# A change to a kernel

A Trainium2 kernel in raw Bass. Each change is traced through the code before it is run; then its result is given, and at the end why.

## The inputs

From the reference program:

~~~python
D_MODEL = 1024
BATCH = 1
SEQ = 1024
DEPTH = 1
DEC_BATCH = 8
DEC_SEQ = 4
PAST_LEN = 8192
PAGE_SIZE = 128
GROUP_DIM = 64
W_A = 6 * GROUP_DIM
W_B = 4 * GROUP_DIM
W_C = 6 * GROUP_DIM
D_MIX = W_A + W_B + W_C
D_IN = 2 * W_A + W_B + 3 * W_C
CONV_A_WIDTH = 31
CONV_A_HIST = CONV_A_WIDTH - 1
POOL_WINDOWS = (2, 4, 8, 16)
POOL_GROUP = W_B // len(POOL_WINDOWS)
POOL_HIST = max(POOL_WINDOWS) - 1
CONV_C_WIDTH = 3
CONV_C_HIST = CONV_C_WIDTH - 1
N_EXPERT_GROUPS = 4
EXPERTS_PER_GROUP = 4
N_EXPERTS = N_EXPERT_GROUPS * EXPERTS_PER_GROUP
TOP_K = 2
D_EXPERT = 512
LN_EPS = 1e-5
DEEPNORM_ALPHA = (2 * DEPTH) ** 0.25
DEEPNORM_BETA = (8 * DEPTH) ** -0.25
kernel_name = 'hybrid_conv_pool_shortconv_hiermoe_step'
_drawn_inputs = setup_inputs
def setup_inputs(seed: int = 0) -> dict:
    key = jax.random.key(seed)
    ks = jax.random.split(key, 32)
    f = jnp.float32
    nrm = lambda k, shape, s: jax.random.normal(k, shape, f) * s
    L = DEPTH
    return {
        'x_prompt': nrm(ks[0], (BATCH, SEQ, D_MODEL), 1.0),
        'x_sample': nrm(ks[1], (DEC_BATCH, DEC_SEQ, D_MODEL), 1.0),
        'state_conv_a': nrm(ks[2], (L, DEC_BATCH, CONV_A_HIST, W_A), 0.5),
        'state_pool_b': nrm(ks[3], (L, DEC_BATCH, POOL_HIST, W_B), 1.0),
        'state_conv_c': nrm(ks[4], (L, DEC_BATCH, CONV_C_HIST, W_C), 0.5),
        'w_in': nrm(ks[5], (L, D_MODEL, D_IN), D_MODEL ** -0.5),
        'b_in': nrm(ks[6], (L, D_IN), 0.02),
        'conv_a_w': nrm(ks[7], (L, CONV_A_WIDTH, W_A), CONV_A_WIDTH ** -0.5),
        'conv_a_b': nrm(ks[8], (L, W_A), 0.02),
        'ln_a_g': 1.0 + nrm(ks[9], (L, W_A), 0.02),
        'ln_a_b': nrm(ks[10], (L, W_A), 0.02),
        'w_pool': nrm(ks[11], (L, len(POOL_WINDOWS), POOL_GROUP, POOL_GROUP), POOL_GROUP ** -0.5),
        'pool_scale': 1.0 + nrm(ks[12], (L, W_B), 0.1),
        'conv_c_w': nrm(ks[13], (L, CONV_C_WIDTH, W_C), CONV_C_WIDTH ** -0.5),
        'w_out': nrm(ks[14], (L, D_MIX, D_MODEL), DEEPNORM_BETA * D_MIX ** -0.5),
        'b_out': nrm(ks[15], (L, D_MODEL), 0.02),
        'ln1_g': 1.0 + nrm(ks[16], (L, D_MODEL), 0.02),
        'ln1_b': nrm(ks[17], (L, D_MODEL), 0.02),
        'w_router_group': nrm(ks[18], (L, D_MODEL, N_EXPERT_GROUPS), D_MODEL ** -0.5),
        'b_router_group': nrm(ks[19], (L, N_EXPERT_GROUPS), 0.01),
        'w_router_expert': nrm(ks[20], (L, D_MODEL, N_EXPERTS), D_MODEL ** -0.5),
        'b_router_expert': nrm(ks[21], (L, N_EXPERTS), 0.01),
        'w_gate': nrm(ks[22], (L, N_EXPERTS, D_MODEL, D_EXPERT), D_MODEL ** -0.5),
        'w_up': nrm(ks[23], (L, N_EXPERTS, D_MODEL, D_EXPERT), D_MODEL ** -0.5),
        'w_down': nrm(ks[24], (L, N_EXPERTS, D_EXPERT, D_MODEL), DEEPNORM_BETA * D_EXPERT ** -0.5),
        'ln2_g': 1.0 + nrm(ks[25], (L, D_MODEL), 0.02),
        'ln2_b': nrm(ks[26], (L, D_MODEL), 0.02),
    }
def setup_inputs(seed=0):
    import zlib
    import numpy as np
    out = dict(_drawn_inputs(seed))
    spreads = {}
    factors = {'conv_a_b': 4.577,
     'ln_a_g': 20.035,
     'ln_a_b': 41.254,
     'b_out': 11.719,
     'b_router_group': 22.072,
     'b_router_expert': 20.41,
     'ln2_g': 21.992,
     'ln2_b': 21.958,
     'pool_scale': 3.786,
     'state_conv_c': 2.714}
    for name, (base, spread) in spreads.items():
        noise = np.random.default_rng([zlib.crc32(name.encode()), seed]).standard_normal(out[name].shape)
        drawn = base * np.exp(spread * noise) if base else spread * noise
        out[name] = __import__('jax').numpy.asarray(drawn.astype(out[name].dtype))
    for name, factor in factors.items():
        out[name] = (out[name] * factor).astype(out[name].dtype)
    return out
~~~

## The kernel

This version passes the check below. Parts that the changes do not touch are left out, as marked.

~~~python
from contextlib import ExitStack
import concourse.bass as bass
from concourse import mybir
F32 = mybir.dt.float32
F32R = mybir.dt.float32r
BF16 = mybir.dt.bfloat16
I32 = mybir.dt.int32
U32 = mybir.dt.uint32
ALU = mybir.AluOpType
ACT = mybir.ActivationFunctionType
AX = mybir.AxisListType.X
ds = bass.ds
P = 128
D = 1024
SEQ, DECB, DECT = 1024, 8, 4
NS = DECB * DECT
TOK = SEQ + NS
KD = D // P
NT = (TOK + P - 1) // P
GRP = TOK // 3
LASTP = SEQ - 2 * GRP
WA, WB, WC = 384, 256, 384
CA, CB, CC = WA // P, WB // P, WC // P
D_IN = 2 * WA + WB + 3 * WC
NCH = D_IN // P
TAPS, HA = 31, 30
HB = 15
HC = 2
NG, EPG = 4, 4
NE = NG * EPG
F = 512
KF = F // P
EPS = 1e-5
ALPHA = 2.0 ** 0.25
MAXT = (2 * TOK + NE * (P - 1)) // P
NTAB = MAXT + 2
YT = MAXT + 1
BLK_VAL, BLK_GATE, BLK_U, BLK_BG, BLK_CG, BLK_H = 0, CA, 2 * CA, 2 * CA + CB, 2 * CA + CB + CC, 2 * CA + CB + 2 * CC
ORDER = ([b for c in range(CA) for b in (BLK_VAL + c, BLK_GATE + c)] + [BLK_U, BLK_U + 1]
         + [b for c in range(CC) for b in (BLK_CG + c, BLK_H + c)] + [BLK_BG + c for c in range(CC)])
LA, LAS = HA + SEQ, HA + DECT
EXTA = CA * (LA + DECB * LAS)
LB, LBS = HB + SEQ, HB + DECT
LC, LCS = HC + SEQ, HC + DECT
OFF_B = 2 * 2 * D
OFF_C = OFF_B + CB * (LB + DECB * LBS)
OFF_STAGE = OFF_C + CC * (LC + DECB * LCS)
OFF_BC = 4 * 2 * D
RAWW = OFF_BC + 3 * D
class Tally:
    def __init__(self, sem):
        self.sem, self.n = sem, 0
    def __call__(self, ins, by=1):
        ins.then_inc(self.sem, by)
        self.n = self.n + by
        return self.n
def build(nc, x_prompt, x_sample, st_a, st_b, st_c, w_in, b_in, conv_a_w, conv_a_b, ln_a_g, ln_a_b,
          w_pool, pool_scale, conv_c_w, w_out, b_out, ln1_g, ln1_b, w_rg, b_rg, w_re, b_re,
          w_gate, w_up, w_down, ln2_g, ln2_b, y_p, y_s, na_p, na_s, nb_p, nb_s, nc_p, nc_s):
    x1_dram = nc.dram_tensor("x1_rows", (TOK, D), F32).ap()
    y_dram = nc.dram_tensor("expert_rows", (YT * P, D), F32).ap()
    xp, xs = x_prompt[0], x_sample.rearrange("b t d -> (b t) d")
    yp, ys = y_p[0], y_s.rearrange("b t d -> (b t) d")
    with ExitStack() as ctx:
        def sb(name, shape, dt):
            return ctx.enter_context(nc.sbuf_tensor(name, shape, dt))
        sems = {}
        def S(name):
            if name not in sems:
                sems[name] = ctx.enter_context(nc.semaphore(name))
            return sems[name]
        BIG = sb("BIG", [P, 2 * KD * TOK], F32R)
        WD = sb("WD", [P, 2 * KF * D], F32R)
        TH = sb("TH", [P, 3 * D], F32R)
        RAW = sb("RAW", [P, RAWW], F32)
        MIX = sb("MIX", [P, KD * TOK], F32)
        F2 = sb("F2", [P, 4 * TOK], F32)
        C = sb("C", [P, 912], F32)
        TRI = sb("TRI", [P, 2, P], BF16)
        NTI = sb("NTI", [P, 2 * NE + 1], I32)
        PS = ctx.enter_context(nc.psum_tensor("PS", [P, 8, 512], F32))
        col = [0]
        def const(n):
            a = col[0]
            col[0] += n
            assert col[0] <= 912
            return C[:, a:a + n]
# ... lines 88 to 94 left out
        def pcol(block):
            return pcB[:, block:block + 1] if isinstance(block, int) else pcB[:, ds(block, 1)]
        COL_CB, COL_G, COL_B, COL_PS, COL_CW = NCH, NCH + 3, NCH + 6, NCH + 9, NCH + 11
# ... lines 98 to 104 left out
        def ext(off, chunks, length, slen):
            a = RAW[:, off:off + chunks * length].rearrange("p (c t) -> p c t", c=chunks)
            o = off + chunks * length
            b = RAW[:, o:o + chunks * DECB * slen].rearrange("p (c b t) -> p c b t", c=chunks, b=DECB)
            return a, b
        aP, aS = ext(0, CA, LA, LAS)
        bP, bS = ext(OFF_B, CB, LB, LBS)
        cP, cS = ext(OFF_C, CC, LC, LCS)
# ... lines 113 to 115 left out
        mix = MIX[:, :].rearrange("p (c t) -> p c t", c=KD)
# ... lines 117 to 123 left out
        def mx(n):
            a = moff[0]
            moff[0] += n
            assert moff[0] <= KD * TOK
            return MIX[:, a:a + n]
        def bank(b, n=512, rows=P):
            return PS[0:rows, b, 0:n]
        def rows_of(i):
            return P if i < NT - 1 else TOK - (NT - 1) * P
        rc = rcnt.rearrange("p (c t) -> p c t", c=CB)
        L = wpool[:, 0:NT * 20].rearrange("p (i c) -> p i c", i=NT)
# ... lines 135 to 156 left out
        carrier = mx(3)
        xg, yrow, hid = F2[:, 0:D], F2[:, TOK:TOK + D], F2[:, 2 * TOK:2 * TOK + F]
        x1c = [RAW[:, i * D:(i + 1) * D] for i in range(8)] + [RAW[:, OFF_BC:OFF_BC + D]]
        bc_g2, bc_b2 = RAW[:, OFF_BC + D:OFF_BC + 2 * D], RAW[:, OFF_BC + 2 * D:OFF_BC + 3 * D]
        yg = [MIX[:, i * D:(i + 1) * D] for i in range(4)] + [F2[:, i * TOK:i * TOK + D] for i in range(4)]
        out_a = RAW[:, OFF_STAGE:OFF_STAGE + 3 * WA].rearrange("p (s n) -> p s n", s=3)
        out_b = RAW[:, OFF_B:OFF_B + 3 * WB].rearrange("p (s n) -> p s n", s=3)
        out_ap, out_c = (RAW[:, OFF_B + 3 * WB + i * WA:OFF_B + 3 * WB + (i + 1) * WA] for i in range(2))
        out_cp = RAW[:, OFF_STAGE + 3 * WA:OFF_STAGE + 4 * WA]
        stdev = [F2[:, 2 * TOK + g * GRP:2 * TOK + (g + 1) * GRP] for g in range(3)]
        wsum_p = [mix[:, 5 + i] for i in range(2)]
        wsum_s = [RAW[:, OFF_STAGE + i * DECB * LBS:OFF_STAGE + (i + 1) * DECB * LBS]
                  .rearrange("p (b t) -> p b t", b=DECB) for i in range(2)]
        prods = [(mix[:, 5 + c], F2[:, TOK:2 * TOK], mix[:, 6 + c] if c < CC - 1 else gs) for c in range(CC)]
        PER_A, PER_B = P // LAS, P // LBS
        squares = [F2[:, q * TOK:(q + 1) * TOK].rearrange("p (c t) -> p c t", c=CA) for q in range(2)]
        vec_rows = MIX[:, 0:2 * P].rearrange("p (s n) -> p s n", s=2)
        hist_a = MIX[:, 2 * P:2 * P + 2 * WA].rearrange("p (s n) -> p s n", s=2)
        hist_b = MIX[:, 2 * P + 2 * WA:2 * P + 2 * WA + WB]
        hist_c = MIX[:, 2 * P + 2 * WA + WB:2 * P + 3 * WA + WB]
        jobs = ([(f"a{j}", "state_out_a", j + 1) for j in range(3)]
                + [(n, "state_out_bc", j + 2) for j, n in enumerate(("b01", "b2", "a3"))]
                + [(f"p{c}{g}", "pool_out", 3 * c + g + 1) for c in range(CB) for g in range(3)]
                + [(n, "state_out_bc", j + 5) for j, n in enumerate(("c0", "c1"))]
                + [(f"m{g}", "centred", 3 * (g + 1)) for g in range(3)]
                + [(f"v{g}", "stdev_a", g + 1) for g in range(3)])
        job_no = {name: j for j, (name, _, _) in enumerate(jobs)}
        MB = {name: 6 + j % 2 for j, (name, _, _) in enumerate(jobs)}
        def misc_ready(eng, name):
            eng.wait_ge(S("misc_done"), job_no[name] + 1)
        def taps(eng, c, n, w_of, bias, P_, S_, out, sem, base):
            for j in range(n):
                parts = [(out[:, ds(c, 1), h * 512:(h + 1) * 512],
                          P_[:, ds(c, 1), j + h * 512:j + (h + 1) * 512]) for h in range(2)]
                parts.append((out[:, ds(c, 1), SEQ:].rearrange("p a (b t) -> p (a b) t", b=DECB),
                              S_[:, ds(c, 1), :, j:j + DECT].rearrange("p a b t -> p (a b) t")))
                for h, (o, a) in enumerate(parts):
                    if j == 0 and bias is not None:
                        ins = eng.tensor_scalar(o, a, w_of(j), bias, ALU.mult, ALU.add)
                    elif j == 0:
                        ins = eng.tensor_scalar(o, a, w_of(j), None, ALU.mult)
                    else:
                        eng.wait_ge(sem, base + 3 * (j - 1) + h + 1)
                        ins = eng.scalar_tensor_tensor(o, a, w_of(j), o, ALU.mult, ALU.add)
                    ins.then_inc(sem, 1)
        N_U, N_C, N_BG = 2 * CA, 2 * CA + CB, 2 * CA + CB + 2 * CC
        LO_DVE, LO_POOL = (0, 2, 3, 4), (1, 5)
        def wait_lo(eng, e, u):
            if u in LO_DVE:
                eng.wait_ge(S("unit_lo_dve"), len(LO_DVE) * e + LO_DVE.index(u) + 1)
            else:
                eng.wait_ge(S("unit_lo_pool"), len(LO_POOL) * e + LO_POOL.index(u) + 1)
        def unit_parts(u):
            if u < 4:
                return wo[:, 0, 2 * u:2 * u + 2, :], wo[:, 1, 2 * u:2 * u + 2, :]
            return wd[:, 0, 2 * (u - 4):2 * (u - 3), :], wd[:, 1, 2 * (u - 4):2 * (u - 3), :]
        def unit_raw(u):
            return unit[u].rearrange("p (k n) -> p k n", k=2)
        def first_last(eng, e):
            return [eng.value_load(NTI[0:1, ds(e + h * NE, 1)], min_val=0, max_val=MAXT - 1) for h in range(2)]
        def expert_tiles(eng, tile):
            eng.wait_ge(S("counts_ready"), 3)
            def one(e, splits):
                first, last = first_last(eng, e)
                with eng.If(first < last):
                    with eng.Fori(first, last) as t:
                        tile(t, e, False)
                tile(last, e, splits)
            with eng.Fori(0, NE - 1) as e:
                one(e, True)
            one(NE - 1, False)
        def load_unit(sp, e, u):
            if u < 4:
                for h, w in enumerate((w_gate, w_up)):
                    src = w[0, ds(e, 1)].rearrange("a (p k) f -> p (a k) f", p=P)[:, 2 * u:2 * u + 2, :]
                    sp.dma_start(unit_raw(u)[:, :, h * F:(h + 1) * F], src).then_inc(S(f"unit_raw{u}"), 16)
            else:
                v = u - 4
                src = w_down[0, ds(e, 1), v * 2 * P:(v + 1) * 2 * P, :].rearrange("a (k p) n -> p (a k) n", p=P)
                sp.dma_start(unit_raw(u), src).then_inc(S(f"unit_raw{u}"), 16)
        block = ctx.enter_context(nc.Block())
        @block.sync
        def _(sp):
            def load_x(i):
                sp.dma_start(xrow[i][0:rows_of(i)], xs if i == NT - 1 else xp[i * P:(i + 1) * P, :]
                             ).then_inc(S(f"x_rows{i}"), 16)
            def load_w(n, q, block_):
                src = w_in[0, :, ds(block_ * P, P)].rearrange("(k p) m -> p k m", p=P)
                sp.dma_start(wraw[q].rearrange("p (k m) -> p k m", k=KD), src).then_inc(S(f"win_raw{q}"), 16)
# ... lines 246 to 249 left out
            def win_pair(n, b0, b1):
                for q, b in enumerate((b0, b1)):
                    sp.wait_ge(S("win_lo"), n + q - 1)
                    load_w(n + q, q, b)
            with sp.Fori(1, CA) as c:
# ... lines 255 to 258 left out
            win_pair(N_BG, BLK_BG, BLK_BG + 1)
            sp.wait_ge(S("win_lo"), N_BG + 1)
            load_w(N_BG + 2, 0, BLK_BG + 2)
            sp.wait_ge(S("state_out_a"), 3)
# ... lines 263 to 265 left out
            def load_wo(u):
                sp.dma_start(unit_raw(u), w_out[0, u * 2 * P:(u + 1) * 2 * P, :].rearrange("(k p) n -> p k n", p=P)
                             ).then_inc(S(f"wo_raw{u}"), 16)
            def load_t(i):
                sp.dma_start(trow[(i + 2) % 3][0:rows_of(i)], xs if i == NT - 1 else xp[i * P:(i + 1) * P, :]
                             ).then_inc(S(f"x_again{i % 3}"), 16)
# ... lines 272 to 284 left out
            sp.dma_start(nc_p[0, 0], out_cp[0:HC, :]).then_inc(S("state_stored_bc"), 16)
            sp.wait_ge(S("tap_products"), CC)
            sp.wait_ge(S("state_stored_bc"), 16 * (2 * DECB + 3))
            load_wo(2)
            load_wo(3)
            sp.wait_ge(S("win_lo"), NCH)
            sp.wait_ge(S("state_stored_a"), 16 * DECB)
            for dst, src in ((bc_bo, b_out), (bc_g1, ln1_g), (bc_b1, ln1_b)):
                sp.dma_start(dst, src[0:1, :].to_broadcast((P, D))).then_inc(S("ln1_rows"), 16)
            misc_ready(sp, "v2")
            sp.wait_ge(S("ln_a_norm"), 9)
            load_t(0)
            load_t(1)
            load_t(2)
            for i in range(NT):
                sp.wait_ge(S("x1_ready"), i + 1)
                M = rows_of(i)
                sp.dma_start(x1_dram[i * P:i * P + M, :], trow[(i + 2) % 3][0:M]).then_inc(S("x1_stored"), 16)
                if i + 3 < NT:
                    sp.wait_ge(S("x1_stored"), 16 * (i + 1))
                    sp.wait_ge(S("x1_turned"), i + 1)
                    load_t(i + 3)
# ... lines 307 to 323 left out
            for i in range(NT):
                M = rows_of(i)
# ... lines 326 to 334 left out
        def _(pool):
            own = Tally(S("pool_setup"))
            def then(ins):
                pool.wait_ge(own.sem, own(ins))
# ... lines 339 to 360 left out
            pool.dma_start(brt[:, NG:], b_re[0:1, :].to_broadcast((P, NE))).then_inc(S("router_in"), 16)
            def win_lo(n, q):
                pool.wait_ge(S("win_hi"), n + 1)
                pool.tensor_tensor(win[:, q, 1], wraw[q].rearrange("p (k m) -> p k m", k=KD),
                                   win[:, q, 0].bitcast(F32), ALU.subtract).then_inc(S("win_lo"), 1)
            def gate_mul(m, n, P_, S_, c, hist):
                pool.wait_ge(S("projected"), n)
                pool.wait_ge(S("history_in"), 4)
                p_, s_ = P_[:, ds(c, 1), hist:hist + SEQ], S_[:, ds(c, 1), :, hist:hist + DECT]
                pool.tensor_tensor(p_, p_, gs[:, 0:SEQ].rearrange("p (a t) -> p a t", a=1), ALU.mult
                                   ).then_inc(S("gate_mul"), 1)
                pool.tensor_tensor(s_, s_, gs[:, SEQ:].rearrange("p (a b t) -> p a b t", a=1, b=DECB), ALU.mult
                                   ).then_inc(S("gate_mul"), 1)
# ... lines 374 to 381 left out
            def window_sum(c, i):
                lo, step = 2 ** (i + 1) - 1, 2 ** i
                a = bP[:, c] if i == 0 else t[(i - 1) % 2]
                b = bS[:, c] if i == 0 else u[(i - 1) % 2]
                if i > 0:
                    pool.wait_ge(sums.sem, sums.n)
                sums(pool.tensor_tensor(t[i % 2][:, lo:LB], a[:, lo:LB], a[:, lo - step:LB - step], ALU.add))
                sums(pool.tensor_tensor(u[i % 2][:, :, lo:LBS], b[:, :, lo:LBS], b[:, :, lo - step:LBS - step],
                                        ALU.add))
            def minus_token(c):
                pool.wait_ge(sums.sem, sums.n)
                m = mix[:, CA + c]
                for h in range(2):
                    r = slice(64 * h, 64 * h + 64)
                    if c + h > 0:
                        pool.wait_ge(S("pool_head"), 2 * c + h)
                    pool.tensor_tensor(m[r, 0:HB + 1], t[h][r, HB:2 * HB + 1], rc[r, c], ALU.mult
                                       ).then_inc(S("pool_head"), 1)
                pool.wait_ge(S("pool_head"), 2 * (c + 1))
                pool.wait_ge(S("window_scaled"), c + 1)
                pool.tensor_tensor(m[:, 0:SEQ], m[:, 0:SEQ], bP[:, c, HB:], ALU.subtract).then_inc(S("pooled"), 1)
                ms = m[:, SEQ:].rearrange("p (b t) -> p b t", b=DECB)
                pool.tensor_tensor(ms, ms, bS[:, c, :, HB:], ALU.subtract).then_inc(S("pooled"), 1)
            def short_conv(c):
                o, p1, p2 = prods[c]
                pool.wait_ge(S("tap_products"), c + 1)
                pool.tensor_tensor(o, o, p1, ALU.add).then_inc(S("short_conv"), 1)
                pool.wait_ge(S("short_conv"), 2 * c + 1)
                pool.tensor_tensor(o, o, p2, ALU.add).then_inc(S("short_conv"), 1)
            win_lo(N_U + 2, 0)
            pool.wait_ge(S("projected"), N_U + 1)
            for i in range(2):
                window_sum(0, i)
            win_lo(N_U + 3, 1)
            pool.wait_ge(S("rcnt_ready"), 1)
            minus_token(0)
            pool.wait_ge(S("projected"), N_U + 2)
            window_sum(1, 0)
            win_lo(N_C + 2, 0)
            window_sum(1, 1)
            window_sum(1, 2)
            win_lo(N_C + 3, 1)
            gate_mul(3, N_C + 2, cP, cS, 0, HC)
            window_sum(1, 3)
            win_lo(N_C + 4, 0)
            win_lo(N_C + 5, 1)
            gate_mul(4, N_C + 4, cP, cS, 1, HC)
            minus_token(1)
            short_conv(0)
            win_lo(N_BG, 0)
            win_lo(N_BG + 1, 1)
            gate_mul(5, N_C + 6, cP, cS, 2, HC)
            short_conv(1)
            short_conv(2)
            win_lo(NCH - 1, 0)
            for g in range(3):
                pool.wait_ge(S("rstd_a"), g + 1)
                for c in range(CA):
                    m = mix[:, c, g * GRP:(g + 1) * GRP]
                    pool.tensor_tensor(m, m, stdev[g], ALU.mult).then_inc(S("ln_a_norm"), 1)
            def mix_lo(i):
                M = rows_of(i)
                pool.wait_ge(S("mix_hi"), i + 1)
                pool.tensor_tensor(mhl[:, i % 2, 1, :, 0:M], mix[:, :, i * P:i * P + M],
                                   mhl[:, i % 2, 0, :, 0:M].bitcast(F32), ALU.subtract).then_inc(S("mix_lo"), 1)
            mix_lo(0)
            mix_lo(1)
            pool.wait_ge(S("ln1_rows"), 48)
            for i in range(NT):
                M = rows_of(i)
# ... lines 452 to 454 left out
                pool.wait_ge(S("x1_normed"), i + 1)
                pool.tensor_tensor(r, r, bc_g1[0:M], ALU.mult).then_inc(S("x1_scaled"), 1)
                pool.wait_ge(S("x1_scaled"), i + 1)
                pool.tensor_tensor(r, r, bc_b1[0:M], ALU.add).then_inc(S("x1_ready"), 1)
            own2 = Tally(S("route_consts"))
            pool.wait_ge(S("mix_lo"), NT)
            for dst, n, base, step, mult in ((ig, P, 0, 1, 0), (it, NTAB, 0, 1, 0), (tokid, NT, 0, P, 1),
                                             (dsc, EPG, EPG, -1, 0)):
                own2(pool.iota(dst, [[step, n]], base=base, channel_multiplier=mult,
                               allow_small_or_imprecise_dtypes=True))
            pool.memset(carrier[:, 0:1], 0.0).then_inc(S("y_free"), 1)
            pool.memset(carrier[:, 1:2], 0.0).then_inc(S("y_copied"), 1)
            def gather(t):
                pool.tensor_copy(idxc, table[:, ds(t, 1)]).then_inc(S("index_copied"), 1)
                pool.wait_ge(S("index_copied"), t + 1)
                pool.tensor_tensor(carrier[:, 0:1], epsc, epsc, ALU.add)
                pool.indirect_dma_start(xg, None, x1_dram, bass.IndirectOffsetOnAxis(ap=idxc, axis=0)
                                        ).then_inc(S("rows_in"), 16)
            def lo_unit(e, u):
                h, l = unit_parts(u)
                pool.wait_ge(S("unit_hi"), 6 * e + u + 1)
                pool.tensor_tensor(l, unit_raw(u), h.bitcast(F32), ALU.subtract).then_inc(S("unit_lo_pool"), 1)
# ... lines 477 to 483 left out
            def tile(t, e, last):
                if last:
                    lo_unit(e + 1, LO_POOL[0])
                pool.wait_ge(S("xe_turned"), t + 2)
                gather(t + 2)
                pool.wait_ge(S("y_copied"), t + 2)
                pool.dma_start(y_dram[ds(t * P, P), :], yrow).then_inc(S("y_stored"), 16)
                if last:
                    lo_unit(e + 1, LO_POOL[1])
                pool.wait_ge(S("y_stored"), 16 * t + 16)
                pool.tensor_tensor(carrier[:, 1:2], epsc, epsc, ALU.add).then_inc(S("y_free"), 1)
# ... lines 495 to 501 left out
            def gather_y(i):
                M = rows_of(i)
                if i >= 4:
                    pool.wait_ge(S("out_weighed"), i - 3)
                for c in range(2):
                    pool.indirect_dma_start(yg[2 * (i % 4) + c][0:M], None, y_dram,
                                            bass.IndirectOffsetOnAxis(ap=slot[0:M, c, i:i + 1], axis=0)
                                            ).then_inc(S(f"y_back{i % 4}"), 16)
# ... lines 510 to 512 left out
            for i in range(NT):
                M = rows_of(i)
# ... lines 515 to 519 left out
        def _(act):
# ... lines 521 to 535 left out
            def win_hi(n, q):
                act.wait_ge(S(f"win_raw{q}"), 16 * ((n - q) // 2 + 1) if isinstance(n, int) else (n - q) * 8 + 16)
                act.activation(win[:, q, 0], wraw[q].rearrange("p (k m) -> p k m", k=KD), ACT.Copy
                               ).then_inc(S("win_hi"), 1)
            win_hi(0, 0)
            win_hi(1, 1)
            def x_hi(i, q, M):
                act.wait_ge(S("x_turned"), i + 1)
                for h in range(2):
                    act.activation(xT[:, 0, 4 * h:4 * h + 4, ds(i * P, M)],
                                   bank(2 * q + h).rearrange("p (k m) -> p k m", k=4)[:, :, 0:M], ACT.Copy
                                   ).then_inc(S("x_hi"), 1)
# ... lines 548 to 551 left out
            def evacuate(n, q, col_, func, dst_p, dst_s):
                act.wait_ge(S("multiplied"), n + 1)
                b = pcol(col_)
                for g in range(2):
                    act.activation(dst_p(g * GRP, GRP), bank(3 * q + g, GRP), func, bias=b)
                act.activation(dst_p(2 * GRP, LASTP), bank(3 * q + 2, LASTP), func, bias=b)
                act.activation(dst_s, bank(3 * q + 2, GRP)[:, LASTP:].rearrange("p (b t) -> p b t", b=DECB),
                               func, bias=b).then_inc(S("projected"), 1)
            def to_ext(n, q, col_, P_, S_, c, hist, func=ACT.Identity):
                evacuate(n, q, col_, func,
                         lambda a, m: P_[:, ds(c, 1), hist + a:hist + a + m].rearrange("p a t -> p (a t)"),
                         S_[:, ds(c, 1), :, hist:hist + DECT].rearrange("p a b t -> p (a b) t"))
            def to_gs(n, q, col_, func):
                evacuate(n, q, col_, func, lambda a, m: gs[:, a:a + m],
                         gs[:, SEQ:].rearrange("p (b t) -> p b t", b=DECB))
            act.wait_ge(S("vectors_ready"), 2)
            def gated(c):
                to_ext(2 * c, 0, BLK_VAL + c, aP, aS, c, HA)
                win_hi(2 * c + 2, 0)
                if not (isinstance(c, int) and c == 0):
                    act.wait_ge(S("gate_mul"), 2 * c)
                to_gs(2 * c + 1, 1, BLK_GATE + c, ACT.Sigmoid)
                win_hi(2 * c + 3, 1)
# ... lines 575 to 580 left out
            def window_scale(c):
                act.wait_ge(S("window_sums"), 4 if c == 0 else 12)
                m = mix[:, CA + c]
                for h in range(2):
                    r = slice(64 * h, 64 * h + 64)
                    w = winv[r, c:c + 1]
                    act.activation(m[r, HB + 1:SEQ], wsum_p[h][r, 2 * HB + 1:LB], ACT.Copy, scale=w)
                    mm = act.activation(m[r, SEQ:].rearrange("p (b t) -> p b t", b=DECB), wsum_s[h][r, :, HB:],
                                        ACT.Copy, scale=w)
                mm.then_inc(S("window_scaled"), 1)
            def tap_products(c):
                act.wait_ge(S("gate_mul"), 2 * (CA + c + 1))
                if c > 0:
                    act.wait_ge(S("short_conv"), 2 * c)
                for j in range(3):
                    w = pcol(COL_CW + j * CC + c)
                    act.activation(prods[c][j][:, 0:SEQ], cP[:, c, j:j + SEQ], ACT.Copy, scale=w)
                    mm = act.activation(prods[c][j][:, SEQ:].rearrange("p (b t) -> p b t", b=DECB),
                                        cS[:, c, :, j:j + DECT], ACT.Copy, scale=w)
                mm.then_inc(S("tap_products"), 1)
            act.wait_ge(S("rcnt_ready"), 1)
            window_scale(0)
            for c in range(CC):
                to_ext(N_C + 2 * c, 0, BLK_CG + c, cP, cS, c, HC)
                win_hi(N_C + 2 * c + 2, 0)
                if c == 2:
                    act.wait_ge(S("pooled"), 4)
                    tap_products(0)
                act.wait_ge(S("gate_mul"), 2 * (CA + c))
                to_gs(N_C + 2 * c + 1, 1, BLK_H + c, ACT.Identity)
# ... lines 611 to 613 left out
            def state_out(name, dst, rows, n, sem):
                misc_ready(act, name)
                act.activation(dst[0:rows], bank(MB[name], n, rows), ACT.Copy).then_inc(S(sem), 1)
            for j in range(3):
                state_out(f"a{j}", out_a[:, j, :], min(PER_A, DECB - PER_A * j) * LAS, WA, "state_out_a")
            nb0 = min(PER_B, DECB)
            misc_ready(act, "b2")
            for name, h, dst, rows in (("b01", 0, out_b[:, 0, :], nb0 * LBS), ("b01", 1, out_b[:, 1, :], (DECB - nb0) * LBS),
                                       ("b2", 0, out_b[:, 2, :], HB)):
                act.activation(dst[0:rows], bank(MB[name], 512, rows)[:, h * WB:(h + 1) * WB], ACT.Copy
                               ).then_inc(S("state_out_bc"), 1)
            state_out("a3", out_ap, HA, WA, "state_out_bc")
            tap_products(1)
            for c in range(CB):
                for g in range(3):
                    misc_ready(act, f"p{c}{g}")
                    act.activation(mix[:, CA + c, g * GRP:(g + 1) * GRP], bank(MB[f"p{c}{g}"], GRP), ACT.Copy,
                                   scale=pcol(COL_PS + c)).then_inc(S("pool_out"), 1)
            tap_products(2)
            act.wait_ge(S("multiplied"), N_BG + 1)
            win_hi(NCH - 1, 0)
            state_out("c0", out_c, DECB * LCS, WC, "state_out_bc")
            state_out("c1", out_cp, HC, WC, "state_out_bc")
            act.wait_ge(S("short_conv"), 2 * CC)
            for g in range(3):
                act.wait_ge(S("centred"), 3 * (g + 1))
                if g == 2:
                    misc_ready(act, "v0")
                act.activation(squares[g % 2], mix[:, 0:CA, g * GRP:(g + 1) * GRP], ACT.Square
                               ).then_inc(S("squared"), 1)
            act.wait_ge(S("win_lo"), NCH)
            for g in range(3):
                misc_ready(act, f"v{g}")
                act.activation(stdev[g], bank(MB[f"v{g}"], GRP), ACT.Sqrt, bias=epsc, scale=1.0 / WA
                               ).then_inc(S("stdev_a"), 1)
            def swish(g):
                for c in range(CA):
                    act.wait_ge(S("ln_a_norm"), 3 * g + c + 1)
                    m = mix[:, c, g * GRP:(g + 1) * GRP]
                    act.activation(m, m, ACT.Silu, bias=pcol(COL_B + c), scale=pcol(COL_G + c)
                                   ).then_inc(S("swished"), 1)
            def wo_hi(u):
                act.wait_ge(S("xT_used" if u < 3 else "multiplied"), u + 1 if u < 3 else NCH)
                act.wait_ge(S(f"wo_raw{u}"), 16)
                act.activation(unit_parts(u)[0], unit_raw(u), ACT.Copy).then_inc(S("wo_hi"), 1)
            def mix_hi(i):
                M = rows_of(i)
                act.activation(mhl[:, i % 2, 0, :, 0:M], mix[:, :, i * P:i * P + M], ACT.Copy).then_inc(S("mix_hi"), 1)
            swish(0)
            wo_hi(0)
# ... lines 664 to 666 left out
            act.wait_ge(S("pool_out"), 6)
            act.wait_ge(S("short_done"), 3 * CC)
            mix_hi(0)
            wo_hi(2)
            wo_hi(3)
            mix_hi(1)
            def turn_copy(i):
                M = rows_of(i)
                act.wait_ge(S("x1_turned"), i + 1)
                act.wait_ge(S("routed"), i)
                act.activation(x1T[:, :, 0:M], PS[:, 4:6, :].rearrange("p b (k m) -> p (b k) m", k=4)[:, :, 0:M],
                               ACT.Copy).then_inc(S("x1T_ready"), 1)
            for i in range(NT):
                M = rows_of(i)
# ... lines 681 to 691 left out
            def hi_unit(e, u):
                h, _l = unit_parts(u)
                act.wait_ge(S(f"unit_raw{u}"), (32 if u < 4 else 16) * (e + 1))
                act.activation(h, unit_raw(u), ACT.Copy).then_inc(S("unit_hi"), 1)
# ... lines 696 to 705 left out
            def xe_hi(t):
                act.wait_ge(S("xe_turned"), t + 1)
                act.activation(xe[:, 0], PS[:, 2:4, :].rearrange("p b (k m) -> p (b k) m", k=4), ACT.Copy
                               ).then_inc(S("xe_hi"), 1)
# ... lines 710 to 737 left out
            for i in range(NT):
                M = rows_of(i)
                act.wait_ge(S(f"x1_back{i}"), 16)
                act.activation(x1c[i][0:M], x1c[i][0:M], ACT.Copy, scale=ALPHA).then_inc(S("x1_alpha"), 1)
            for i in range(NT):
                M = rows_of(i)
# ... lines 744 to 749 left out
        def _(dve):
# ... lines 751 to 762 left out
            def x_lo(i, q, M):
                for h in range(2):
                    dve.wait_ge(S("x_hi"), 2 * i + h + 1)
                    dve.tensor_tensor(xT[:, 1, 4 * h:4 * h + 4, ds(i * P, M)],
                                      bank(2 * q + h).rearrange("p (k m) -> p k m", k=4)[:, :, 0:M],
                                      xT[:, 0, 4 * h:4 * h + 4, ds(i * P, M)].bitcast(F32), ALU.subtract
                                      ).then_inc(S("x_lo"), 1)
# ... lines 770 to 781 left out
            dve.tensor_copy(bS[:, :, :, 0:HB], bank(7, 240).rearrange("p (c b t) -> p c b t", c=CB, b=DECB)
                            ).then_inc(S("history_in"), 1)
            dve.tensor_copy(cS[:, :, :, 0:HC], bank(7)[:, 256:304].rearrange("p (c b t) -> p c b t", c=CC, b=DECB)
                            ).then_inc(S("history_in"), 1)
            def conv_a(c):
                dve.wait_ge(S("gate_mul"), 2 * (c + 1))
                taps(dve, c, TAPS, lambda j: pcA[:, ds(j * CA + c, 1)], pcol(COL_CB + c), aP, aS, mix,
                     S("conv_taps"), 3 * TAPS * c)
            with dve.Fori(0, CA) as c:
                conv_a(c)
            for g in range(3):
                misc_ready(dve, f"m{g}")
                for c in range(CA):
                    m = mix[:, c, g * GRP:(g + 1) * GRP]
                    dve.scalar_tensor_tensor(m, bank(MB[f"m{g}"], GRP), -1.0 / WA, m, ALU.mult, ALU.add
                                             ).then_inc(S("centred"), 1)
            def norm_a(g):
                dve.wait_ge(S("stdev_a"), g + 1)
                dve.reciprocal(stdev[g], stdev[g]).then_inc(S("rstd_a"), 1)
            def short_mul(c):
                dve.wait_ge(S("multiplied"), N_BG + c + 1)
                dve.wait_ge(S("short_conv"), 2 * (c + 1))
                for g in range(3):
                    m = mix[:, 5 + c, g * GRP:(g + 1) * GRP]
                    dve.scalar_tensor_tensor(m, bank(3 * (c % 2) + g, GRP), pcol(BLK_BG + c), m, ALU.add, ALU.mult
                                             ).then_inc(S("short_done"), 1)
            short_mul(0)
            short_mul(1)
            for g in range(3):
                norm_a(g)
            def wo_lo(u):
                dve.wait_ge(S("wo_hi"), u + 1)
                dve.tensor_tensor(unit_parts(u)[1], unit_raw(u), unit_parts(u)[0].bitcast(F32), ALU.subtract
                                  ).then_inc(S("wo_lo"), 1)
            wo_lo(0)
            wo_lo(1)
            short_mul(2)
            wo_lo(2)
            wo_lo(3)
            dve.wait_ge(S("pool_out"), 6)
            dve.memset(L[:, NT - 1, :], 0.0).then_inc(S("logits_cleared"), 1)
            dve.wait_ge(S("ln1_rows"), 48)
            def stats(i, r, sem):
                q, M = i % 2, rows_of(i)
                for h in range(2):
                    dve.bn_stats(bn[q][0:M, h], r[:, h * 512:(h + 1) * 512]).then_inc(S("bn_steps" + sem), 1)
                dve.wait_ge(S("bn_steps" + sem), 2 * (i + 1))
                dve.bn_aggr(mv[q][0:M], bn[q][0:M].rearrange("p h s -> p (h s)")).then_inc(S("stats" + sem), 1)
            def scales(i, sem):
                q, M = i % 2, rows_of(i)
                dve.wait_ge(S("stdev" + sem), i + 1)
                dve.reciprocal(rstd[q][0:M], sd[q][0:M]).then_inc(S("norm" + sem), 1)
                dve.wait_ge(S("norm" + sem), 2 * i + 1)
                dve.scalar_tensor_tensor(nmr[q][0:M], mv[q][0:M, 0:1], -1.0, rstd[q][0:M], ALU.mult, ALU.mult
                                         ).then_inc(S("norm" + sem), 1)
            def logits(i):
                M = rows_of(i)
                dve.wait_ge(S("routed"), i + 1)
                dve.tensor_tensor(L[0:M, i, :], bank(6, NG + NE, M), brt[0:M], ALU.add).then_inc(S("logits"), 1)
            for i in range(NT):
                M = rows_of(i)
                r = trow[(i + 2) % 3][0:M]
                dve.wait_ge(S(f"x_again{i % 3}"), 16 * (i // 3 + 1))
                dve.scalar_tensor_tensor(r, r, ALPHA, bc_bo[0:M], ALU.mult, ALU.add).then_inc(S("residual"), 1)
                dve.wait_ge(S("residual"), i + 1)
                dve.wait_ge(S("out_multiplied"), i + 1)
# ... lines 848 to 860 left out
            def do(ins):
                dve.wait_ge(step.sem, step(ins))
            def over(a, n):
                return a.rearrange("p (i o) -> p i o", o=1).to_broadcast((P, NT, n))
            def last4(a):
                return a.rearrange("p (o c) -> p o c", o=1).to_broadcast((P, NT, NG))
# ... lines 867 to 869 left out
            G, E = L[:, :, 0:NG], L[:, :, NG:]
            def first_max(v, top, eq, ohv, m):
                do(dve.tensor_reduce(top, v, AX, ALU.max))
                do(dve.tensor_tensor(eq, v, over(top, NG), ALU.is_equal))
                do(dve.tensor_tensor(eq, eq, last4(dsc), ALU.mult))
                do(dve.tensor_reduce(m, eq, AX, ALU.max))
                do(dve.tensor_tensor(ohv, last4(dsc), over(m, NG), ALU.is_equal))
# ... lines 877 to 943 left out
            def lo_unit(e, u):
                h, l = unit_parts(u)
                dve.wait_ge(S("unit_hi"), 6 * e + u + 1)
                dve.tensor_tensor(l, unit_raw(u), h.bitcast(F32), ALU.subtract).then_inc(S("unit_lo_dve"), 1)
            for u in LO_DVE:
                lo_unit(0, u)
            def xe_lo(t):
                dve.wait_ge(S("xe_hi"), t + 1)
                dve.tensor_tensor(xe[:, 1], PS[:, 2:4, :].rearrange("p b (k m) -> p (b k) m", k=4),
                                  xe[:, 0].bitcast(F32), ALU.subtract).then_inc(S("xe_lo"), 1)
            xe_lo(0)
            def tile(t, e, last):
                def hidden(h):
                    dve.wait_ge(S("silu_done"), 2 * t + h + 1)
                    v = hid[:, h * 256:(h + 1) * 256]
                    dve.tensor_tensor(v, v, bank(h)[:, 256:512], ALU.mult).then_inc(S("hidden"), 1)
                def he_lo(h):
                    dve.wait_ge(S("he_hi"), 2 * t + h + 1)
                    dve.tensor_tensor(he[:, 1, 2 * h:2 * h + 2, :],
                                      bank(4)[:, h * 256:(h + 1) * 256].rearrange("p (k m) -> p k m", k=2),
                                      he[:, 0, 2 * h:2 * h + 2, :].bitcast(F32), ALU.subtract).then_inc(S("he_lo"), 1)
# ... lines 965 to 978 left out
            def finish(i):
                M = rows_of(i)
                dve.wait_ge(S("out_normed"), i + 1)
                dve.tensor_tensor(x1c[i][0:M], x1c[i][0:M], bc_g2[0:M], ALU.mult).then_inc(S("out_scaled"), 1)
            for i in range(NT):
                M = rows_of(i)
# ... lines 985 to 999 left out
        def _(pe):
            def turn(out, in_, n):
                return pe.transpose(out, in_, ident[0:n, 0:n])
# ... lines 1003 to 1024 left out
            mm.then_inc(S("small_turned"), 1)
            def project(n, q, between=(), used=None):
                pe.wait_ge(S("win_lo"), n + 1)
                for c in range(KD):
                    for small in between[c - 1] if 0 < c <= len(between) else ():
                        small()
                    for ws, xs_ in ((0, 0), (0, 1), (1, 0)):
                        for g in range(3):
                            mm = pe.matmul(bank(3 * q + g, GRP), win[:, q, ws, c, :],
                                           xT[:, xs_, c, g * GRP:(g + 1) * GRP],
                                           start=(c == 0 and ws + xs_ == 0), stop=(c == KD - 1 and ws == 1))
                    if used and c in (1, 3, 5):
                        mm.then_inc(S(used), 1)
                mm.then_inc(S("multiplied"), 1)
# ... lines 1039 to 1047 left out
            def job(name):
                j = job_no[name]
                if j >= 2:
                    _n, s_, v = jobs[j - 2]
                    pe.wait_ge(S(s_), v)
                return bank(MB[name])
            def summed(name, src):
                o = job(name)
                for c in range(CA):
                    mm = pe.matmul(o[:, 0:GRP], ones, src(c), start=(c == 0), stop=(c == CA - 1))
                mm.then_inc(S("misc_done"), 1)
            def turn_rows(name, *srcs, chunks):
                o = job(name)
                for h, src in enumerate(srcs):
                    for c in range(chunks):
                        r = src(c)
                        mm = turn(o[0:r.shape[1], (h * chunks + c) * P:(h * chunks + c + 1) * P], r, P)
                mm.then_inc(S("misc_done"), 1)
            def sequences(S_, c, b0, n):
                return S_[:, c, b0:b0 + n, :].rearrange("p b t -> p (b t)")
            nb0 = min(PER_B, DECB)
            def state_a(j):
                return lambda: turn_rows(f"a{j}", lambda c: sequences(aS, c, PER_A * j, min(PER_A, DECB - PER_A * j)), chunks=CA)
            def state(name, chunks, *srcs):
                return lambda: turn_rows(name, *srcs, chunks=chunks)
            def pool_linear(c, g):
                return lambda: pe.matmul(job(f"p{c}{g}")[:, 0:GRP], wpool[:, c * P:(c + 1) * P],
                                         mix[:, CA + c, g * GRP:(g + 1) * GRP], start=True, stop=True
                                         ).then_inc(S("misc_done"), 1)
            def mean(g):
                def run():
                    pe.wait_ge(S("conv_taps"), 3 * TAPS * CA)
                    summed(f"m{g}", lambda c: mix[:, c, g * GRP:(g + 1) * GRP])
                return run
            def variance(g):
                def run():
                    pe.wait_ge(S("squared"), g + 1)
                    summed(f"v{g}", lambda c: squares[g % 2][:, c])
                return run
            pe.wait_ge(S("gate_mul"), 2 * CA)
            pe.wait_ge(S("pooled"), 4)
            pe.wait_ge(S("wpool_in"), 64)
            pe.wait_ge(S("projected"), N_BG - 1)
            project(N_BG, 0, ((state_a(0), state_a(1)),
                              (state_a(2), state("b01", CB, lambda c: sequences(bS, c, 0, nb0),
                                                 lambda c: sequences(bS, c, nb0, DECB - nb0))),
                              (state("b2", CB, lambda c: bP[:, c, SEQ:]),),
                              (state("a3", CA, lambda c: aP[:, c, SEQ:]), pool_linear(0, 0)),
                              (pool_linear(0, 1), pool_linear(0, 2)), (pool_linear(1, 0), pool_linear(1, 1)),
                              (pool_linear(1, 2),)))
            pe.wait_ge(S("projected"), N_BG)
            pe.wait_ge(S("gate_mul"), 2 * (CA + CC))
            project(N_BG + 1, 1, ((), (state("c0", CC, lambda c: sequences(cS, c, 0, DECB)),
                                       state("c1", CC, lambda c: cP[:, c, SEQ:])), (), (), (mean(0),), (mean(1),),
                                  (mean(2),)))
            pe.wait_ge(S("short_done"), 3)
            project(N_BG + 2, 0, ((variance(0),), (variance(1),), (variance(2),)), "xT_used")
            def route(i):
                M = rows_of(i)
                pe.wait_ge(S("x1T_ready"), i + 1)
                pe.wait_ge(S("router_in"), 64)
                if i > 0:
                    pe.wait_ge(S("logits"), i)
                for c in range(KD):
                    mm = pe.matmul(bank(6, NG + NE, M), x1T[:, c, 0:M], wrt[:, c * 20:(c + 1) * 20],
                                   start=(c == 0), stop=(c == KD - 1))
                mm.then_inc(S("routed"), 1)
            def turn_x1(i):
                M = rows_of(i)
                pe.wait_ge(S("x1_ready"), i + 1)
                if i > 0:
                    pe.wait_ge(S("x1T_ready"), i)
                for c in range(KD):
                    mm = turn(bank(4 + c // 4)[:, (c % 4) * P:(c % 4) * P + M],
                              trow[(i + 2) % 3][0:M, c * P:(c + 1) * P], M)
                mm.then_inc(S("x1_turned"), 1)
            for i in range(NT):
                M = rows_of(i)
# ... lines 1126 to 1157 left out
            for c in range(2):
                pe.wait_ge(S("one_hot"), c + 1)
                for i in range(NT):
                    M = rows_of(i)
# ... lines 1162 to 1164 left out
            def turn_xe(t):
                pe.wait_ge(S("rows_in"), 16 * t + 16)
                for c in range(KD):
                    mm = turn(bank(2 + c // 4)[:, (c % 4) * P:(c % 4 + 1) * P], xg[:, c:D:KD], P)
                mm.then_inc(S("xe_turned"), 1)
            def turn_hid(h):
                for c in (2 * h, 2 * h + 1):
                    mm = turn(bank(4)[:, c * P:(c + 1) * P], hid[:, c * P:(c + 1) * P], P)
                mm.then_inc(S("hid_turned"), 1)
# ... lines 1174 to 1209 left out
_INS = ["x_prompt", "x_sample", "state_conv_a", "state_pool_b", "state_conv_c", "w_in", "b_in", "conv_a_w",
# ... lines 1211 to 1213 left out
_OUTS = [(1, SEQ, D), (DECB, DECT, D), (1, 1, HA, WA), (1, DECB, HA, WA), (1, 1, HB, WB), (1, DECB, HB, WB),
         (1, 1, HC, WC), (1, DECB, HC, WC)]
def kernel(**inputs):
# ... lines 1217 to 1222 left out
    for name in _INS:
        a = _np.ascontiguousarray(inputs[name])
        arrays[f"in_{name}"] = a
        args.append(nc.dram_tensor(f"in_{name}", a.shape, _mybir.dt.from_np(a.dtype), kind="ExternalInput").ap())
    for i, shape in enumerate(_OUTS):
        args.append(nc.dram_tensor(f"out_{i}", shape, _mybir.dt.float32, kind="ExternalOutput").ap())
# ... lines 1229 to 1232 left out
~~~

## The check

Each version is built for the chip and then run in the instruction-level simulator with its race detector on. The run must end, and the outputs must be finite and agree with the reference within bounds. A version can fail by a data race, a semaphore race, a deadlock, NaN or inf, wrong values, a read of memory that it has not written, or a refusal by the build. The simulator fills memory that was never written with NaN and refuses most reads of bytes that still belong to an earlier tile.

## Change 1, to the kernel above

~~~diff
--- before.py
+++ after.py
@@ -169,7 +169,7 @@
                   .rearrange("p (b t) -> p b t", b=DECB) for i in range(2)]
         prods = [(mix[:, 5 + c], F2[:, TOK:2 * TOK], mix[:, 6 + c] if c < CC - 1 else gs) for c in range(CC)]
         PER_A, PER_B = P // LAS, P // LBS
-        squares = [F2[:, q * TOK:(q + 1) * TOK].rearrange("p (c t) -> p c t", c=CA) for q in range(2)]
+        squares = F2[:, 3 * TOK:4 * TOK].rearrange("p (c t) -> p c t", c=CA)
         vec_rows = MIX[:, 0:2 * P].rearrange("p (s n) -> p s n", s=2)
         hist_a = MIX[:, 2 * P:2 * P + 2 * WA].rearrange("p (s n) -> p s n", s=2)
         hist_b = MIX[:, 2 * P + 2 * WA:2 * P + 2 * WA + WB]
@@ -177,8 +177,8 @@
         jobs = ([(f"a{j}", "state_out_a", j + 1) for j in range(3)]
                 + [(n, "state_out_bc", j + 2) for j, n in enumerate(("b01", "b2", "a3"))]
                 + [(f"p{c}{g}", "pool_out", 3 * c + g + 1) for c in range(CB) for g in range(3)]
+                + [(f"m{g}", "centred", 3 * (g + 1)) for g in range(3)]
                 + [(n, "state_out_bc", j + 5) for j, n in enumerate(("c0", "c1"))]
-                + [(f"m{g}", "centred", 3 * (g + 1)) for g in range(3)]
                 + [(f"v{g}", "stdev_a", g + 1) for g in range(3)])
         job_no = {name: j for j, (name, _, _) in enumerate(jobs)}
         MB = {name: 6 + j % 2 for j, (name, _, _) in enumerate(jobs)}
@@ -294,6 +294,7 @@
             misc_ready(sp, "v2")
             sp.wait_ge(S("ln_a_norm"), 9)
             load_t(0)
+            sp.wait_ge(S("short_conv"), 2 * CC)
             load_t(1)
             load_t(2)
             for i in range(NT):
@@ -427,18 +428,13 @@
             win_lo(N_C + 5, 1)
             gate_mul(4, N_C + 4, cP, cS, 1, HC)
             minus_token(1)
+            win_lo(N_BG, 0)
             short_conv(0)
-            win_lo(N_BG, 0)
             win_lo(N_BG + 1, 1)
             gate_mul(5, N_C + 6, cP, cS, 2, HC)
             short_conv(1)
+            win_lo(NCH - 1, 0)
             short_conv(2)
-            win_lo(NCH - 1, 0)
-            for g in range(3):
-                pool.wait_ge(S("rstd_a"), g + 1)
-                for c in range(CA):
-                    m = mix[:, c, g * GRP:(g + 1) * GRP]
-                    pool.tensor_tensor(m, m, stdev[g], ALU.mult).then_inc(S("ln_a_norm"), 1)
             def mix_lo(i):
                 M = rows_of(i)
                 pool.wait_ge(S("mix_hi"), i + 1)
@@ -623,24 +619,26 @@
                 act.activation(dst[0:rows], bank(MB[name], 512, rows)[:, h * WB:(h + 1) * WB], ACT.Copy
                                ).then_inc(S("state_out_bc"), 1)
             state_out("a3", out_ap, HA, WA, "state_out_bc")
-            tap_products(1)
             for c in range(CB):
                 for g in range(3):
                     misc_ready(act, f"p{c}{g}")
                     act.activation(mix[:, CA + c, g * GRP:(g + 1) * GRP], bank(MB[f"p{c}{g}"], GRP), ACT.Copy,
                                    scale=pcol(COL_PS + c)).then_inc(S("pool_out"), 1)
-            tap_products(2)
+            tap_products(1)
             act.wait_ge(S("multiplied"), N_BG + 1)
             win_hi(NCH - 1, 0)
+            def square(g):
+                act.wait_ge(S("centred"), 3 * (g + 1))
+                if g > 0:
+                    misc_ready(act, f"v{g - 1}")
+                act.activation(squares, mix[:, 0:CA, g * GRP:(g + 1) * GRP], ACT.Square).then_inc(S("squared"), 1)
+            act.wait_ge(S("win_lo"), NCH - 1)
+            square(0)
             state_out("c0", out_c, DECB * LCS, WC, "state_out_bc")
             state_out("c1", out_cp, HC, WC, "state_out_bc")
-            act.wait_ge(S("short_conv"), 2 * CC)
-            for g in range(3):
-                act.wait_ge(S("centred"), 3 * (g + 1))
-                if g == 2:
-                    misc_ready(act, "v0")
-                act.activation(squares[g % 2], mix[:, 0:CA, g * GRP:(g + 1) * GRP], ACT.Square
-                               ).then_inc(S("squared"), 1)
+            square(1)
+            tap_products(2)
+            square(2)
             act.wait_ge(S("win_lo"), NCH)
             for g in range(3):
                 misc_ready(act, f"v{g}")
@@ -798,6 +796,10 @@
             def norm_a(g):
                 dve.wait_ge(S("stdev_a"), g + 1)
                 dve.reciprocal(stdev[g], stdev[g]).then_inc(S("rstd_a"), 1)
+                dve.wait_ge(S("rstd_a"), g + 1)
+                for c in range(CA):
+                    m = mix[:, c, g * GRP:(g + 1) * GRP]
+                    dve.tensor_tensor(m, m, stdev[g], ALU.mult).then_inc(S("ln_a_norm"), 1)
             def short_mul(c):
                 dve.wait_ge(S("multiplied"), N_BG + c + 1)
                 dve.wait_ge(S("short_conv"), 2 * (c + 1))
@@ -806,9 +808,9 @@
                     dve.scalar_tensor_tensor(m, bank(3 * (c % 2) + g, GRP), pcol(BLK_BG + c), m, ALU.add, ALU.mult
                                              ).then_inc(S("short_done"), 1)
             short_mul(0)
-            short_mul(1)
             for g in range(3):
                 norm_a(g)
+            short_mul(1)
             def wo_lo(u):
                 dve.wait_ge(S("wo_hi"), u + 1)
                 dve.tensor_tensor(unit_parts(u)[1], unit_raw(u), unit_parts(u)[0].bitcast(F32), ALU.subtract
@@ -1082,7 +1084,7 @@
             def variance(g):
                 def run():
                     pe.wait_ge(S("squared"), g + 1)
-                    summed(f"v{g}", lambda c: squares[g % 2][:, c])
+                    summed(f"v{g}", lambda c: squares[:, c])
                 return run
             pe.wait_ge(S("gate_mul"), 2 * CA)
             pe.wait_ge(S("pooled"), 4)
@@ -1097,11 +1099,11 @@
                               (pool_linear(1, 2),)))
             pe.wait_ge(S("projected"), N_BG)
             pe.wait_ge(S("gate_mul"), 2 * (CA + CC))
-            project(N_BG + 1, 1, ((), (state("c0", CC, lambda c: sequences(cS, c, 0, DECB)),
-                                       state("c1", CC, lambda c: cP[:, c, SEQ:])), (), (), (mean(0),), (mean(1),),
-                                  (mean(2),)))
+            project(N_BG + 1, 1, ((mean(0),), (mean(1),), (mean(2),),
+                                  (state("c0", CC, lambda c: sequences(cS, c, 0, DECB)),
+                                   state("c1", CC, lambda c: cP[:, c, SEQ:])), (variance(0),), (), ()))
             pe.wait_ge(S("short_done"), 3)
-            project(N_BG + 2, 0, ((variance(0),), (variance(1),), (variance(2),)), "xT_used")
+            project(N_BG + 2, 0, ((variance(1),), (), (), (variance(2),)), "xT_used")
             def route(i):
                 M = rows_of(i)
                 pe.wait_ge(S("x1T_ready"), i + 1)
~~~

### Trace

**Step 1. The hunks.**
- `squares` becomes one buffer, `F2[:, 3*TOK:4*TOK]`, shape [128, 3, 352].
- `jobs`: `m0..m2` move ahead of `c0, c1`, which changes `job_no` and `MB`.
- SP: a wait `short_conv >= 6` before `load_t(1)`.
- Pool: `win_lo(14)` and `win_lo(16)` move ahead of `short_conv(0)` and `short_conv(2)`. The `ln_a_norm` loop and its `rstd_a` waits are removed.
- ACT: `tap_products(1)` and `tap_products(2)` move later. A new `square(g)` appears. The wait `short_conv >= 6` is dropped and `win_lo >= 16` is added.
- DVE: `norm_a` gains the multiplies, and `short_mul(1)` moves after the `norm_a` loop.
- PE: `variance` reads `squares`. The means, `c0`, `c1` and `v0` run inside `project(15)`, and `v1`, `v2` inside `project(16)`.

**Step 2. Constants and jobs.** CA=3, CB=2, CC=3, NCH=17, N_BG=14, GRP=352.
- Job numbers: a0..a2 = 0..2, b01=3, b2=4, a3=5, p00..p12 = 6..11, m0..m2 = 12..14, c0=15, c1=16, v0..v2 = 17..19.
- PE issues m0, m1, m2, c0, c1, v0, then v1, v2. This matches the list, so `misc_done` counts agree.
- Banks: m0 6, m1 7, m2 6, c0 7, c1 6, v0 7, v1 6, v2 7.
- `job` waits on the consumer of job j-2: m0 `pool_out>=5`, m1 `pool_out>=6`, m2 `centred>=3`, c0 `centred>=6`, c1 `centred>=9`, v0 `state_out_bc>=5`, v1 `state_out_bc>=6`, v2 `stdev_a>=1`.
- ACT increments `state_out_bc` three times for b01/b2, once for a3, then c0 gives 5 and c1 gives 6. The values hold.

**Step 3. Can `project(15)` start and finish?**
- Before it, PE waits `gate_mul >= 12`, from Pool's `gate_mul(5, ...)`. Ahead of that on Pool are `short_conv(0)` (`tap_products>=1`, issued in ACT's `c == 2` trip) and `win_lo(15)`. Neither needs the moved ACT work.
- m0..m2 need `pool_out` 6, which ACT gives after `project(14)`'s jobs, and DVE's centring.
- v0 needs `squared>=1` and `state_out_bc>=5`. ACT's order is `tap_products(1)` (`gate_mul>=10`, `short_conv>=2`), `multiplied>=15`, `win_hi(16)`, `win_lo>=16`, `square(0)` (`centred>=3`), `state_out c0` (`misc_done>=16`). All of these can be met before v0.
- `project(15)` completes, giving `multiplied` = 16 and `misc_done` = 18.

**Step 4. Does v2 wait on something that waits on v2?**
- PE waits `short_done>=3`. This comes from `short_mul(0)`, which needs `multiplied>=15` and `short_conv>=2`, and DVE reaches it after centring.
- `project(16)` waits `win_lo>=17`. Pool does `short_conv(1)` (`tap_products>=2`) and then `win_lo(16)` (`win_hi>=17`), both available.
- v1 needs `squared>=2`. `square(1)` waits `centred>=6` and `misc_done>=18`, both met.
- ACT `tap_products(2)` needs `gate_mul>=12` and `short_conv>=4`, both met. `square(2)` waits `misc_done>=19`, which v1 gives.
- The Sqrt for g=0 needs `misc_done>=18` and gives `stdev_a`=1. v2 then runs, and Sqrt 1 and 2 follow.
- On DVE, `norm_a(0..2)` need only `stdev_a`. Then `short_mul(1)` needs `multiplied>=16` and `short_conv>=4`.
- `project(16)` uses banks 0..2, freed by `short_done>=3`, and does not need `short_mul(1)`. No cycle closes.

**Step 5. Single `squares` buffer between ACT and PE.** `square(g)` for g>0 waits `misc_ready(v{g-1})`, incremented on the last matmul of `summed`. The Trainium skill, "TensorE: Matmul & The Clock Gate", states that matmuls complete in program order. The earlier reads are therefore finished, and PE's read waits `squared>=g+1`.

**Step 6. What else lives in `F2[:, 3*TOK:4*TOK]`?**
- Printed uses of `F2` in this phase: `prods[c][1]` is `F2[:, TOK:2*TOK]` and `stdev` is `F2[:, 2*TOK:3*TOK]`.
- `prods[2][2]` is `gs`, a [128, TOK] buffer. The definitions of `gs`, `wraw`, `unit` and `trow` are left out.
- The dropped wait `short_conv>=6` guarded the old `squares[1]`, which equals `prods[c][1]`. The new buffer leaves that quarter.
- The passing code has `act.wait_ge(S("win_lo"), NCH)` before writing `stdev`, which fits the third quarter being `wraw[0]`, last read by `win_lo(16, 0)`.
- The new `win_lo >= NCH-1` = 16 is the completion of `win_lo(15, 1)`, the last read of `wraw[1]`. The last printed load into q=1 is `win_pair(14, ...)`, and `load_w(16, 0, ...)` goes to q=0. This fits the fourth quarter being `wraw[1]`, and `gs` the first quarter, the old `squares[0]`.
- On the printed lines no live reader of the fourth quarter remains. The layout itself stays unconfirmed.

**Step 7. Moved `tap_products`.**
- `tap_products(1)` writes `mix[:,6]`, the second `F2` quarter and `mix[:,7]`. It waits `short_conv>=2`, so `short_conv(0)`'s reads of `mix[:,6]` and `F2` are done. `wsum_p` in `mix[:,5:7]` was finished by `pooled>=4`.
- `tap_products(2)` writes `mix[:,7]`, `F2` and `gs` after `short_conv>=4`, and `gate_mul>=12` closes the last gate read of `gs`.
- `short_mul(1)` updates `mix[:,6]` after `short_conv>=4`, and `short_mul(2)` updates `mix[:,7]` after 6. Each `short_conv` and `gate_mul` wait sits inside its function and moved with it.

**Step 8. Removed waits.**
- ACT's `short_conv>=6` formerly stood before `stdev_a`, and so before `ln_a_norm>=9` on SP. `load_t(1)` and `load_t(2)` regain it through the new SP wait. `load_t(0)` writes `trow[2]`, which the passing code guards with `ln_a_norm>=9`, the last read of `stdev`. That read is now on DVE and still counts to 9.
- ACT `mix_hi(0)` waits `short_done>=9`, which implies `short_conv>=6`.
- Pool lost its `rstd_a` waits. Its next instruction, `mix_lo(0)`, waits `mix_hi>=1`, which follows the swishes and `short_done>=9`. Pool ends up no earlier than before.
- SP `load_wo(2)` waits `tap_products>=3`, now later. `tap_products(2)` does not depend on SP work after that wait, and `load_w(16)` comes before it.

**Step 9. New DVE multiplies.**
- `reciprocal` writes `stdev[g]`, and `dve.wait_ge(S("rstd_a"), g + 1)` orders the read on the same engine.
- `m` was last written by centring. The chain `centred>=3(g+1)`, `square(g)`, `squared`, `v{g}`, Sqrt, `stdev_a>=g+1` orders both that write and ACT's read of `m` ahead of the multiply.
- Both operands are fp32 SBUF [128, 352] starting at partition 0, which is legal. `swish` waits `ln_a_norm >= 3g+c+1`, and the increments come in the same order from one engine.

**Step 10. PSUM.** Banks 6 and 7 alternate under the j-2 waits. v2 (bank 7) waits for the Sqrt of v0 (bank 7), and v1 (bank 6) waits for c1's copy (bank 6). Banks 3..5 are now read later, by `short_mul(1)`. Their next writers belong to the output projection and `turn_x1`, whose loop lines are left out. These consume `mhl`, which follows `short_done>=9`, and DVE's `wo_lo` is issued after `short_mul(1)`.

**Step 11. Forecast.** No deadlock, count mismatch or unordered access follows from the printed lines. The riskiest new access is ACT's write to `F2[:, 3*TOK:4*TOK]` in `square(0)`. It is closed by `act.wait_ge(S("win_lo"), NCH - 1)` provided that quarter holds `wraw[1]`. The remaining risk is a data race through a left-out alias of `F2` or of the weight units. The version is expected to pass.

Verdict before the run: it passes the check (chance of passing: 77 in 100).

### Result

The version passed the check.

## Why change 1 passed

A near version failed with a data race:

~~~text
RaceCondition: Single-core race (core 0)
WRITE(F2) without proper synchronization with prior op READ(F2) which is Pool instruction #79, but this WRITE is only synchronized with Pool instructions through #77. The current op is SDMA packets on HWDGE queue of SP (qSPDynamicHW) engines 0,1,2,3,4,5,6,7,8,9,10,11,12,13,14,15 (#61 on engine 0).
Prior Instruction I-501 :  PL TensorTensor wait:S[short_conv]>=5 out=[dt.float32@MIX_set+7392:[[8448, 128], [1, 1056]]] in=[dt.float32@MIX_set+7392:[[8448, 128], [1, 1056]], dt.float32@F2_set:[[4224, 128], [1, 1056]]] op=AluOpType.add  update:S[short_conv]++1
[cut]
~~~

From that version to this one:

~~~diff
--- before.py
+++ after.py
@@ -295,4 +295,5 @@
             sp.wait_ge(S("ln_a_norm"), 9)
             load_t(0)
+            sp.wait_ge(S("short_conv"), 2 * CC)
             load_t(1)
             load_t(2)
@@ -432,6 +433,6 @@
             win_lo(N_BG + 1, 1)
             gate_mul(5, N_C + 6, cP, cS, 2, HC)
+            short_conv(1)
             win_lo(NCH - 1, 0)
-            short_conv(1)
             short_conv(2)
             def mix_lo(i):
@@ -634,8 +635,8 @@
             act.wait_ge(S("win_lo"), NCH - 1)
             square(0)
-            tap_products(2)
             state_out("c0", out_c, DECB * LCS, WC, "state_out_bc")
             state_out("c1", out_cp, HC, WC, "state_out_bc")
             square(1)
+            tap_products(2)
             square(2)
             act.wait_ge(S("win_lo"), NCH)
~~~

The weak place is SP's reload of x rows into `F2` while Pool's `short_conv(2)` still reads it. In the original kernel ACT's `act.wait_ge(S("short_conv"), 2 * CC)` stood before the squares, so `stdev_a`, `rstd_a` and `ln_a_norm >= 9` carried it to SP's loads. The `ln_a_norm` increments also came from Pool instructions issued behind `short_conv(2)`. The change drops that wait and moves those multiplies to DVE, and `sp.wait_ge(S("short_conv"), 2 * CC)` before `load_t(1)` restores the order.

The near version lacked this line. Its prior instruction I-501 waits `short_conv>=5`, writes `MIX` at 7392 = 7 × 1056 and reads 1056 columns of `F2` from its start. That is the last add of `short_conv(2)`, whose operand is `gs`. The writer is an SP DMA, likely `load_t(1)` into `trow[0]`; the message does not name it. SP was ordered only through Pool #77, likely the end of `short_conv(1)`, reached through `tap_products >= 3`. The read is #79.

The rule: a DMA that overwrites a buffer must be ordered after the last reader, here by a semaphore wait on it or by a chain of waits that leads back to it. The Trainium skill, "DMA: Bandwidth & Descriptors", states that DMA engines do not wait on semaphores and that the issuing sequencer does. The overlap itself comes from the message. On a chip the missing wait could feed x rows into `mix[:, 7]` (not run).

The trace in hindsight. One clause is false: Step 10 says the next writers of banks 3..5 consume `mhl`, but `turn_x1` reads `trow` and waits on `x1_ready`. Step 8 decided it: it followed ACT's dropped `short_conv>=6` to SP's loads and found the new wait before `load_t(1)`. Step 6 tied that dropped wait to the old `squares[1]` alone; it also covered `gs`, the old `squares[0]`. Step 11 ranked `square(0)` riskiest, while the near version broke at the SP load.

Steps 6, 8 (`trow[2]` over `stdev`, the later swishes) and 10 (next writers of banks 3..5) rested on left-out lines. The message confirms `gs` at the start of `F2`. The pass shows no race in the simulator on the fourth quarter, `load_t(0)` or banks 3..5; `wraw[1]` as the fourth quarter stays a guess.

To carry over. When a wait is removed because the buffer next to it moved, follow the semaphore chain downstream of that wait and list every later writer, DMA loads into aliased buffers included, that was ordered only through it; each must still be ordered after the last reader, by a wait of its own or by one ahead of it, as the one new SP wait does for `load_t(1)` and `load_t(2)`.
